# A change to a kernel

A Trainium2 kernel in Tile for eight cores. Each change is traced through the code before it is run; then its result is given, and at the end why.

## The inputs

From the reference program:

~~~python
D_MODEL = 1024
BATCH = 1
SEQ = 512
DEPTH = 2
N_MIXERS = 2
N_NSA_LAYERS = (DEPTH + 1) // 2
N_DIFF_LAYERS = DEPTH // 2
EPS = 1e-6
ROPE_THETA = 500000.0
ROT_FRACTION_DIV = 4
D_FF = 4 * D_MODEL
NEG_INF = -1e30
BIG = 1e9
NSA_HEAD_DIM = 64
NSA_HEADS = D_MODEL // NSA_HEAD_DIM
NSA_KV_GROUPS = 4
NSA_HPG = NSA_HEADS // NSA_KV_GROUPS
CMP_BLOCK = 32
CMP_STRIDE = 16
CMP_HIDDEN = 4 * NSA_HEAD_DIM
SLC_BLOCK = 64
SLC_TOPK = 16
WINDOW = 512
NSA_Q_BLOCK = 32
NSA_KV_WIDTH = NSA_KV_GROUPS * NSA_HEAD_DIM
NSA_IN_SPLITS = [NSA_HEADS * NSA_HEAD_DIM] + [NSA_KV_WIDTH] * 6 + [NSA_HEADS * 3]
NSA_IN_WIDTH = sum(NSA_IN_SPLITS)
DIFF_HEAD_DIM = 64
DIFF_HEADS = D_MODEL // (2 * DIFF_HEAD_DIM)
DIFF_IN_WIDTH = 3 * D_MODEL
ATTN_Q_BLOCK = 128
kernel_name = "hybrid_nsa_diffattn_sqrelu"
_drawn_inputs = setup_float32
def setup_float32(seed: int = 0) -> dict:
    key = jax.random.key(0)
    ks = list(jax.random.split(key, 24))
    nrm = lambda k, shape, s: jax.random.normal(k, shape, jnp.float32) * s
    LA, LB, hd = N_NSA_LAYERS, N_DIFF_LAYERS, NSA_HEAD_DIM
    return {
        "x": nrm(ks[0], (BATCH, SEQ, D_MODEL), 1.0),
        "attn_norm_g": 1.0 + nrm(ks[1], (DEPTH, D_MODEL), 0.02),
        "mlp_norm_g": 1.0 + nrm(ks[2], (DEPTH, D_MODEL), 0.02),
        "nsa_w_in": nrm(ks[3], (LA, D_MODEL, NSA_IN_WIDTH), D_MODEL ** -0.5),
        "nsa_ck_pos": nrm(ks[4], (LA, CMP_BLOCK, hd), 0.1),
        "nsa_ck_w1": nrm(ks[5], (LA, CMP_BLOCK * hd, CMP_HIDDEN), (CMP_BLOCK * hd) ** -0.5),
        "nsa_ck_w2": nrm(ks[6], (LA, CMP_HIDDEN, hd), CMP_HIDDEN ** -0.5),
        "nsa_cv_pos": nrm(ks[7], (LA, CMP_BLOCK, hd), 0.1),
        "nsa_cv_w1": nrm(ks[8], (LA, CMP_BLOCK * hd, CMP_HIDDEN), (CMP_BLOCK * hd) ** -0.5),
        "nsa_cv_w2": nrm(ks[9], (LA, CMP_HIDDEN, hd), CMP_HIDDEN ** -0.5),
        "nsa_w_out": nrm(ks[10], (LA, D_MODEL, D_MODEL), D_MODEL ** -0.5),
        "diff_w_in": nrm(ks[11], (LB, D_MODEL, DIFF_IN_WIDTH), D_MODEL ** -0.5),
        "diff_lq1": nrm(ks[12], (LB, DIFF_HEAD_DIM), 0.1),
        "diff_lk1": nrm(ks[13], (LB, DIFF_HEAD_DIM), 0.1),
        "diff_lq2": nrm(ks[14], (LB, DIFF_HEAD_DIM), 0.1),
        "diff_lk2": nrm(ks[15], (LB, DIFF_HEAD_DIM), 0.1),
        "diff_subln_g": 1.0 + nrm(ks[16], (LB, 2 * DIFF_HEAD_DIM), 0.02),
        "diff_w_out": nrm(ks[17], (LB, D_MODEL, D_MODEL), D_MODEL ** -0.5),
        "mlp_w_up": nrm(ks[18], (DEPTH, D_MODEL, D_FF), D_MODEL ** -0.5),
        "mlp_w_down": nrm(ks[19], (DEPTH, D_FF, D_MODEL), D_FF ** -0.5),
        "final_norm_g": 1.0 + nrm(ks[20], (D_MODEL,), 0.02),
    }
def setup_float32(seed=0):
    import zlib
    import numpy as np
    out = dict(_drawn_inputs(seed))
    spreads = {}
    factors = {'attn_norm_g': 4.751,
     'nsa_ck_pos': 8.0,
     'diff_lq1': 2.945,
     'diff_lq2': 200.0,
     'diff_lk2': 2.707,
     'diff_subln_g': 78.694,
     'final_norm_g': 25.757}
    for name, (base, spread) in spreads.items():
        noise = np.random.default_rng([zlib.crc32(name.encode()), seed]).standard_normal(out[name].shape)
        drawn = base * np.exp(spread * noise) if base else spread * noise
        out[name] = __import__('jax').numpy.asarray(drawn.astype(out[name].dtype))
    for name, factor in factors.items():
        out[name] = (out[name] * factor).astype(out[name].dtype)
    return out
def setup_inputs():
    return {k: jnp.asarray(v).astype(jnp.bfloat16) for k, v in setup_float32(0).items()}
~~~

## The kernel

This version passes the check below. Parts that the changes do not touch are left out, as marked.

~~~python
import math
import numpy as np
import ml_dtypes
from concourse import mybir, bass
from concourse.kernels.custom_comms.mesh import tile_mesh_allgather_device, tile_mesh_alltoall_device
AF = mybir.ActivationFunctionType
ALU = mybir.AluOpType
AX = mybir.AxisListType
BF = mybir.dt.bfloat16
F32 = mybir.dt.float32
F16 = mybir.dt.float16
G8 = [list(range(8))]
EPS = 1e-6
P = 128
NCMP = 31
LINIT = 0.8 - 0.6 * math.exp(-0.3 * 1)
def input_shard_spec():
    ax = ("core_a", "core_b", "hbm")
    return {"mlp_w_up": (None, None, ax), "mlp_w_down": (None, ax, None)}
def _rope_np(pos):
    inv = 1.0 / (500000.0 ** (np.arange(0, 16, 2, dtype=np.float32) / 16))
    ang = pos.astype(np.float32)[:, None] * inv[None, :].astype(np.float32)
    return np.cos(ang).T, np.sin(ang).T
def _tables(pos):
    c, s = _rope_np(pos)
    n = len(pos)
    C = np.ones((128, n), np.float32)
    S = np.zeros((128, n), np.float32)
    for b in (0, 64):
        C[b:b + 8] = c
        C[b + 8:b + 16] = c
        S[b:b + 8] = s
        S[b + 8:b + 16] = s
    return C, S
def _consts():
    I = np.eye(128, dtype=np.float32)
# ... lines 37 to 41 left out
    def dup(M, lo):
        o = np.zeros((128, 128), np.float32)
        blk = M[lo:lo + 64, lo:lo + 64]
        o[lo:lo + 64, 0:64] = blk
        o[lo:lo + 64, 64:128] = blk
        return o
    ones = np.ones((128, 128), np.float32)
    k = np.arange(128)
# ... lines 50 to 61 left out
    C, S = _tables(np.arange(512))
# ... lines 63 to 75 left out
    b16 = ("I", "maskq", "maskT", "ones", "NI", "cmq", "cmT")
    return [[(k, d[k]) for k in h16], [(k, d[k]) for k in b16]]
def kernel(tc, ins, outs):
    nc = tc.nc
# ... lines 80 to 82 left out
    for ti, (pl, npd) in enumerate(zip(parts, (np.float16, ml_dtypes.bfloat16))):
        offs, o = {}, 0
        for nm, a in pl:
            offs[nm] = (o, a.shape[1])
            o += a.shape[1]
        tabs.append((offs, o, nc.inline_tensor(np.concatenate([a for _, a in pl], 1).astype(npd), name=f"ktab{ti}")))
    import contextlib
    es = contextlib.ExitStack()
    with es:
        cp = es.enter_context(tc.sbuf_pool(name="cp", bufs=1))
        wp = es.enter_context(tc.sbuf_pool(name="wp", bufs=1))
        ap = es.enter_context(tc.sbuf_pool(name="ap", bufs=1))
        tp = es.enter_context(tc.sbuf_pool(name="tp", bufs=2))
        ps = es.enter_context(tc.psum_pool(name="ps", bufs=1))
        def mm(shape, dt=F32):
            return ps.tile(shape, dt, name="mm", tag="mm", bufs=4)
        def sc():
            return ps.tile([P, 512], F32, name="sc", tag="sc", bufs=4)
        ET = mybir.EngineType
# ... lines 102 to 106 left out
        xo = cp.tile([64, 1024], BF, name="xo")
        nc.sync.dma_start(out=xo[:], in_=x[0].rearrange("(c t) f -> c t f", c=2)[:, bass.ds(pid * 32, 32), :])
        csts = [cp.tile([P, tabs[ti][1]], dt, name=f"cst{ti}") for ti, dt in ((0, F16), (1, BF))]
        gbc = wp.tile([64, 1024], BF, name="gbc")
        nc.scalar.dma_start(out=gbc[:], in_=ins["attn_norm_g"][0:1, :].to_broadcast([64, 1024]))
        csplit = 6 * 128
        nc.sync.dma_start(out=csts[0][:, 0:csplit], in_=tabs[0][2][:, 0:csplit])
        def K(nm, ti=1):
            o, w = tabs[ti][0][nm]
            return csts[ti][:, o:o + w]
        def H(nm):
            return K(nm, 0)
        w_in = ins["nsa_w_in"][0].rearrange("(k p) c -> p k c", p=P)
        wq = wp.tile([P, 8, 128], BF, name="wq")
        wkv = wp.tile([P, 8, 3, 128], BF, name="wkv")
        wg = wp.tile([P, 8, 32], BF, name="wg")
# ... lines 123 to 125 left out
        def load_kv(i):
            s_, h_ = place[i]
            nc.sync.dma_start(out=wkv[:, :, s_, h_ * 64:(h_ + 1) * 64],
                              in_=w_in[:, :, bass.ds(grp * 64 + (1024 + 256 * i), 64)])
# ... lines 130 to 133 left out
        gb = cp.tile([P, 5, 8], F32, name="gb")
        gnat = cp.tile([64, 1024], BF, name="gnat")
        posn = cp.tile([32, 128], BF, name="posn")
        w1 = wp.tile([P, 32, 256], BF, name="w1", tag="w1")
        w2k = wp.tile([P, 2, 2, 64], BF, name="w2k")
        w2v = wp.tile([P, 2, 64], BF, name="w2v")
# ... lines 140 to 158 left out
        def bg_load(dst, src):
            i_ = nc.sync.dma_start(out=dst, in_=src)
            if len(queued) >= 2:
                tc.add_manual_dep(i_.ins, queued[-2].ins.name, mybir.DependencyInfo(mybir.DependencyClass.Sync, mybir.DependencyReason.SCHED_ONLY),
                                  reason="bounded outstanding loads")
            queued.append(i_)
        def bg_loads():
            for h in range(4):
                load_o(0, h)
            for h in range(2):
                load_up(0, h)
            for h in range(2):
                load_dn(0, h)
        def loads_1(i, src):
            if i == 0:
                load_after(wd[:, 0, 0, 0:1], src)
                for i in range(3):
                    bg_load(wd[:, :, i, :], dw[:, :, bass.ds(pid * 128 + 1024 * i, 128)])
                load_lam()
            elif i == 1:
                load_after(wo[1][:, 0, 0:1], src)
                for h in range(3):
                    load_o(1, h)
            elif i == 2:
                load_after(wo[1][:, 6, 0:1], src)
                load_o(1, 3)
                load_up(1, 0)
                load_up(1, 1)
            else:
                load_after(wdn[1][:, 0, 0:1], src)
                load_dn(1, 0)
                load_dn(1, 1)
        def load_lam():
            for i, nm in enumerate(("diff_lq1", "diff_lk1", "diff_lq2", "diff_lk2")):
                nc.sync.dma_start(out=lv[:, i, :], in_=ins[nm][0:1, :].to_broadcast([P, 64]))
            nc.sync.dma_start(out=gsub[:], in_=ins["diff_subln_g"][0].rearrange("(p o) -> p o", o=1))
        def load_after(ap, src):
            nc.vector.tensor_copy(ap, src)
        wo, wup, wdn = [], [], []
        for l in range(2):
            wo.append(wp.tile([P, 8, 1024], BF, name=f"wo{l}", tag="w1" if l else "wo0"))
            wup.append(wp.tile([P, 8, 512], BF, name=f"wup{l}"))
            wdn.append(wp.tile([P, 4, 1024], BF, name=f"wdn{l}"))
        wd = wp.tile([P, 8, 3, 128], BF, name="wd")
        def load_o(l, h):
            src = ins["nsa_w_out" if l == 0 else "diff_w_out"][0].rearrange("(k p) c -> p k c", p=P)
            ks = slice(h * 2, h * 2 + 2)
            bg_load(wo[l][:, ks], src[:, ks])
        def load_up(l, h):
            ks = slice(h * 4, h * 4 + 4)
            bg_load(wup[l][:, ks], ins["mlp_w_up"][l].rearrange("(k p) c -> p k c", p=P)[:, ks])
        def load_dn(l, h):
            ks = slice(h * 2, h * 2 + 2)
            bg_load(wdn[l][:, ks], ins["mlp_w_down"][l].rearrange("(k p) c -> p k c", p=P)[:, ks])
        dw = ins["diff_w_in"][0].rearrange("(k p) c -> p k c", p=P)
        lv = cp.tile([P, 4, 64], BF, name="lv")
        gsub = cp.tile([P, 1], BF, name="gsub")
        I = K("I")
        I16 = H("I")
        ones = K("ones")
        NI = K("NI")
        cmq = K("cmq").rearrange("p (q n) -> p q n", q=4)
        zz = cp.tile([P, 512], BF, name="zz")
        nc.vector.memset(zz[:], 0.0)
        def warm(n):
            w_ = mm([P, 512])
            for i in range(n):
                nc.tensor.matmul(w_[:], zz[:, 0:128], zz[:], start=True, stop=True)
        epst = cp.tile([P, 1], F32, name="epst")
        nc.vector.memset(epst[:], EPS)
        qT = ap.tile([P, 512], F16, name="qT")
        ksT = ap.tile([P, 512], F16, name="ksT")
        kwT = ap.tile([P, 512], F16, name="kwT")
        kvp = [ap.tile([P, 32, 16], F16, name=f"kvp{i}") for i in range(2)]
        vsb = ap.tile([P, 4, 2, 65], F16, name="vsb")
        nc.gpsimd.memset(vsb[:], 1.0)
        esg = ap.tile([P, 4, 6], F32, name="esg")
        kcT = ap.tile([P, 32], F16, name="kcT")
        vcs = ap.tile([32, 65], F16, name="vcs")
        nc.gpsimd.memset(vcs[:], 1.0)
        qT1 = ap.tile([P, 512], F16, name="qT1")
        kT1 = ap.tile([P, 512], F16, name="kT1")
        v1 = ap.tile([P, 4, 129], F16, name="v1")
        nc.gpsimd.memset(v1[:], 1.0)
        posT = cp.tile([P, 32], BF, name="posT")
        def rstd_of(dst, ss, n, eps):
            l_ = tp.tile(list(dst.shape), F32, name="lnv")
            nc.scalar.activation(l_[:], ss, AF.Ln, bias=eps, scale=1.0 / n)
            nc.scalar.activation(dst, l_[:], AF.Exp, scale=-0.5)
        def a2a(c, src, dst):
            tile_mesh_alltoall_device(tc, dst, src, replica_groups=G8, stream=f"s{c}")
        def ag(c, src, dst):
            tile_mesh_allgather_device(tc, dst, src, "R p f -> S p R f", replica_groups=G8, stream=f"s{c}")
        ha0 = []
        def stage0():
            warm(16)
            ss = tp.tile([64, 1], F32, name="ss0", bufs=1)
            junk = gnat
            s2 = tp.tile([64, 1], F32, name="ss1", bufs=1)
            nc.scalar.activation(junk[:, 0:544], xo[:, 0:544], AF.Square, accum_out=ss[:])
            nc.vector.scalar_tensor_tensor(junk[:, 544:], xo[:, 544:], 1.0, xo[:, 544:], ALU.mult, ALU.mult, accum_out=s2[:])
            nc.vector.tensor_scalar(s2[:], s2[:], 1.0 / 1024, EPS, ALU.mult, ALU.add)
            r = tp.tile([64, 1], F32, name="r0", bufs=1)
            rstd_of(r[:], ss[:], 1024, s2[:])
            hn = tp.tile([64, 1024], F16, name="hn", bufs=1)
            for f in range(2):
                fs = slice(f * 512, (f + 1) * 512)
                nc.vector.scalar_tensor_tensor(hn[:, fs], xo[:, fs], r[:], gbc[:, fs], ALU.mult, ALU.mult)
            pt = mm([P, 8, 64], F16)
            for ft in range(8):
                nc.tensor.transpose(pt[:, ft, :], hn[:, ft * 128:(ft + 1) * 128], I16[0:64, 0:64])
            warm(12)
            for c in range(2):
                hs = tp.tile([P, 8, 32], F16, name=f"hs{c}", bufs=1)
                eng = nc.vector.tensor_copy if c == 0 else nc.scalar.copy
                eng(hs[:], pt[:, :, c * 32:(c + 1) * 32])
                h_ = ap.tile([P, 8, 256], F16, name=f"hx{c}", tag=f"rx{c}", bufs=2)
                ag(c, hs[:].rearrange("p f t -> p (f t)"), h_[:])
                ha0.append(h_)
            h1 = hs[0:1].rearrange("p f t -> p (f t)")
            for dst, n in ((wkv[0:1, 0, 2, :], 128), (wkv[0:1, 0, 0, :], 128), (wg[0:1, 0, 0:1], 1), (posn[0:1, :], 128),
                           (csts[1][0:1, csplit1 - 1:csplit1 + 1], 2), (w2k[0:1, 0, :, 0], 2), (w2v[0:1, 0, 0:1], 1)):
                load_after(dst, h1[:, 0:n])
            load_after(w1[:, 0, 0:1], hs[:, 0, 0:1])
            load_after(gnat[0:5, 0:1], hs[0:5, 0, 0:1])
            loads_b()
            bg_loads()
        def rope_ab(src, cs, n, Ct="C", St="S"):
            a = tp.tile([P, 256], F16, name="ra")
            b = tp.tile([P, 256], F16, name="rb")
            nc.vector.tensor_tensor(a[:, 0:n], src, H(Ct)[:, cs:cs + n], ALU.mult)
            nc.vector.tensor_tensor(b[:, 0:n], src, H(St)[:, cs:cs + n], ALU.mult)
            return a, b
        def rope_mm(dst, a, b, Im, Rm, n):
            nc.tensor.matmul(dst, Im, a[:, 0:n], start=True, stop=False)
            nc.tensor.matmul(dst, Rm, b[:, 0:n], start=False, stop=True)
        def proj(lhs, ha, m=P):
            hv = ha[:].rearrange("p r (f t) -> p r f t", t=32)
            p_ = mm([P, 256])
            for k in range(8):
                nc.tensor.matmul(p_[0:m], lhs(k), hv[:, :, k, :], start=(k == 0), stop=(k == 7))
            return p_
        def proj0(c, early=False):
            cs = c * 256
            ha = ha0[c]
            def kvc():
                cpj = proj(lambda k: wkv[:, k, 0, :], ha)
                if c == 0:
                    posx()
                for i in range(2):
                    nc.vector.tensor_tensor(kvp[i][:, c * 16:(c + 1) * 16, :], cpj[:].rearrange("p (n j) -> p n j", j=16),
                                            posT[:, i * 16:(i + 1) * 16].unsqueeze(1).to_broadcast([P, 16, 16]), ALU.add)
            if early:
                kvc()
                yield
            qp = proj(lambda k: wq[:, k, :], ha)
            qa, qb = rope_ab(qp[:], cs, 256)
            yield
            kp = proj(lambda k: wkv[:, k, 1, :], ha)
            ka, kb = rope_ab(kp[:], cs, 256)
            q2 = mm([P, 256])
            rope_mm(q2[:], qa, qb, I16, H("R"), 256)
            nc.scalar.copy(qT[:, cs:cs + 256], q2[:])
            yield
            vp = proj(lambda k: wkv[:, k, 2, :], ha)
            vt = tp.tile([P, 256], F16, name="vt")
            nc.scalar.copy(vt[:], vp[:])
            k2 = mm([P, 2, 256])
            rope_mm(k2[:, 0, :], ka, kb, H("DIs"), H("DRs"), 256)
            rope_mm(k2[:, 1, :], ka, kb, H("DIw"), H("DRw"), 256)
            nc.scalar.copy(ksT[:, cs:cs + 256], k2[:, 0, :])
            nc.vector.tensor_copy(kwT[:, cs:cs + 256], k2[:, 1, :])
            yield
            if not early:
                kvc()
            vq = mm([P, 2, 128], F16)
            for t in range(2):
                nc.tensor.transpose(vq[:, t, :], vt[:, t * 128:(t + 1) * 128], I16)
            nc.scalar.copy(vsb[:, 2 * c:2 * c + 2, :, 0:64], vq[:].rearrange("p t (b d) -> p t b d", b=2))
            yield
            gp = mm([P, 256])
            hv = ha[:].rearrange("p r (f t) -> p r f t", t=32)
            for k in range(8):
                j = k % 4 * 32
                nc.tensor.matmul(gp[j:j + 32], wg[:, k, :], hv[:, :, k, :], start=(k < 4), stop=(k >= 4))
            z = tp.tile([P, 256], F16, name="z")
            nc.vector.tensor_copy(z[:], gp[:])
            yield
            gt = mm([P, 2, 8])
            for t in range(2):
                nc.tensor.matmul(gt[:, t, :], z[:, t * 128:(t + 1) * 128], H("SEL"), start=True, stop=True)
            eg = esg[:, 2 * c:2 * c + 2, :]
            nc.vector.tensor_scalar(eg, gt[:, :, 0:6], -1.0, 80.0, ALU.mult, ALU.min)
            nc.scalar.activation(eg, eg, AF.Exp)
            yield
        def consts():
            gps = mm([P, 8, 8], BF)
            for ft in range(8):
                nc.tensor.transpose(gps[:, ft, 0:5], gnat[0:5, ft * 128:(ft + 1) * 128], I[0:5, 0:5])
            nc.vector.tensor_copy(gb[:].rearrange("p g f -> p f g"), gps[:, :, 0:5])
            xp = mm([P, 8, 64], BF)
            for ft in range(8):
                nc.tensor.transpose(xp[:, ft, :], xo[:, ft * 128:(ft + 1) * 128], I[0:64, 0:64])
            for c in range(2):
                nc.scalar.copy(v8(xT[c]), xp[:, :, c * 32:(c + 1) * 32])
        def posx():
            pps = mm([P, 32], BF)
            nc.tensor.transpose(pps[:], posn[:], I[0:32, 0:32])
            nc.vector.tensor_copy(posT[:], pps[:])
        lam = cp.tile([P, 4], F32, name="lam")
        gsc = cp.tile([P, 1], F32, name="gsc")
        def lamx():
            lsum = cp.tile([P, 2], F32, name="lsum")
            lj = cp.tile([P, 64], F32, name="lj")
            for i in range(2):
                nc.vector.tensor_tensor(lj[:], lv[:, 2 * i, :], lv[:, 2 * i + 1, :], ALU.mult)
                nc.vector.reduce_sum(lsum[:, i:i + 1], lj[:], axis=AX.X)
            lex = cp.tile([P, 2], F32, name="lex")
            nc.scalar.activation(lex[:], lsum[:], AF.Exp)
            nc.vector.tensor_tensor(lam[:, 0:1], lex[:, 0:1], lex[:, 1:2], ALU.subtract)
            nc.vector.tensor_scalar(lam[:, 1:2], lam[:, 0:1], LINIT, -1.0, ALU.add, ALU.mult)
            nc.vector.tensor_scalar(gsc[:], gsub[:], 1.0 - LINIT, None, ALU.mult)
        def compress():
            hk = mm([P, 2, 32])
            hv = mm([P, 2, 32])
            for hf in range(2):
                for j in range(32):
                    src = kvp[0][:, 0:31, j] if j < 16 else kvp[1][:, 1:32, j - 16]
                    for (lo, dst) in ((0, hk), (64, hv)):
                        nc.tensor.matmul(dst[:, hf, 0:31], w1[lo:lo + 64, j, hf * 128:(hf + 1) * 128],
                                         src[lo:lo + 64], start=(j == 0), stop=(j == 31))
            X = tp.tile([P, 2, 2, 31], F32, name="gx", bufs=1)
            Y = tp.tile([P, 2, 2, 31], F32, name="gy", bufs=1)
            g = tp.tile([P, 2, 2, 31], F16, name="gk", bufs=1)
            nc.scalar.activation(Y[:, 0], hk[:, :, 0:31], AF.Square)
            nc.scalar.activation(Y[:, 1], hv[:, :, 0:31], AF.Square)
            nc.vector.tensor_copy(X[:, 0], hk[:, :, 0:31])
            nc.vector.tensor_copy(X[:, 1], hv[:, :, 0:31])
            fl = lambda t: t[:].rearrange("p a b n -> p (a b n)")
            X_, Y_ = fl(X), fl(Y)
            nc.vector.tensor_scalar(Y_, Y_, 0.044715, 1.0, ALU.mult, ALU.add)
            nc.vector.tensor_tensor(Y_, Y_, X_, ALU.mult)
            nc.vector.tensor_scalar(Y_, Y_, -2.0 * math.sqrt(2.0 / math.pi), 40.0, ALU.mult, ALU.min)
            yield
            nc.scalar.activation(Y_, Y_, AF.Exp)
            nc.scalar.activation(Y_, Y_, AF.Ln, bias=1.0)
            nc.scalar.activation(Y_, Y_, AF.Exp, scale=-1.0)
            yield
            nc.vector.tensor_tensor(fl(g), X_, Y_, ALU.mult)
            yield
            kc = mm([P, 32])
            for hf in range(2):
                nc.tensor.matmul(kc[:, 0:31], w2k[:, hf, :, :].rearrange("p a d -> p (a d)"), g[:, 0, hf, :],
                                 start=(hf == 0), stop=(hf == 1))
            a, b = rope_ab(kc[:, 0:31], 0, 31, "Cc", "Sc")
            vc = mm([32, 64])
            for hf in range(2):
                nc.tensor.matmul(vc[0:31, :], g[:, 1, hf, :], w2v[:, hf, :], start=(hf == 0), stop=(hf == 1))
            nc.scalar.copy(vcs[0:31, 0:64], vc[0:31, :])
            yield
            kc2 = mm([P, 32])
            rope_mm(kc2[:, 0:31], a, b, I16, H("R"), 31)
            nc.vector.tensor_copy(kcT[:, 0:31], kc2[:, 0:31])
            yield
        def S1(q_, k_, qt):
# ... lines 424 to 430 left out
            for h in range(2):
                lo = h * 64
                nc.tensor.matmul(s[h][:, (nk - 1) * 128:nk * 128], q_[lo:lo + 64, qs], k_[lo:lo + 64, qs], start=True, stop=False)
            for h in range(2):
                nc.tensor.matmul(s[h][:, (nk - 1) * 128:nk * 128], I, K("maskq"), start=False, stop=True)
            mx = tp.tile([P, 2], F32, name="mx", bufs=3)
            dg = tp.tile([P, 2, 128], BF, name="dg", bufs=3)
            for h in range(2):
                nc.vector.reduce_max(mx[:, h:h + 1], s[h][:, 0:nk * 128], axis=AX.X)
                nc.vector.tensor_scalar(dg[:, h, :], NI, mx[:, h:h + 1], None, ALU.mult)
            return dg
        def S2(q_, k_, dg, qt):
            nk = qt + 1
            s = [sc(), sc()]
            qs = slice(qt * 128, (qt + 1) * 128)
            pT = tp.tile([P, 2, 512], F16, name="pT", bufs=3)
            for kt in range(nk):
                ks = slice(kt * 128, (kt + 1) * 128)
                for h in range(2):
                    lo = h * 64
                    nc.tensor.matmul(s[h][:, ks], k_[lo:lo + 64, ks], q_[lo:lo + 64, qs], start=(kt == 0), stop=False)
            ks = slice((nk - 1) * 128, nk * 128)
            for h in range(2):
                nc.tensor.matmul(s[h][:, ks], I, K("maskT"), start=False, stop=False)
            for h in range(2):
                nc.tensor.matmul(s[h][:, 0:nk * 128].rearrange("p (k q) -> p k q", q=128), ones,
                                 dg[:, h, :].unsqueeze(1).to_broadcast([P, nk, 128]), start=False, stop=True)
                nc.scalar.activation(pT[:, h, 0:nk * 128], s[h][:, 0:nk * 128], AF.Exp, scale=0.125)
            return pT
        oT = [ap.tile([P, 256], F16, name=f"oT{c}") for c in range(2)]
        osw = [ap.tile([P, 4, 64], F16, name=f"osw{q}") for q in range(4)]
        def scale_o(dst, o, nq, egs):
            den = tp.tile([P, 4], F32, name="den")
            nc.vector.tensor_scalar(den[:], o[:, :, 64], 1e-30, None, ALU.max)
            d2 = den[:].rearrange("p (a h) -> p a h", h=2)
            for a_, eg in enumerate(egs):
                nc.vector.scalar_tensor_tensor(d2[:, a_, :], eg, 1.0, d2[:, a_, :], ALU.add, ALU.mult)
            nc.vector.reciprocal(den[:], den[:])
            nc.vector.tensor_tensor(dst, o[:, :, 0:64], den[:].unsqueeze(2).to_broadcast([P, 4, 64]), ALU.mult)
        def gate(qt, i):
            return esg[:, qt, :].rearrange("p (h b) -> p b h", b=3)[:, i, :]
        def attn_sw(qts):
            us = [(qt, b) for qt in qts for b in range(2)]
            n = len(us)
            ngs, pts, os_ = {}, {}, {}
            kk = (ksT, kwT)
            for i in range(n + 2):
                if i < n:
                    qt, b = us[i]
                    ngs[i] = S1(qT, kk[b], qt)
                if 1 <= i <= n:
                    qt, b = us[i - 1]
                    pts[i - 1] = S2(qT, kk[b], ngs[i - 1], qt)
                if i >= 2:
                    qt, b = us[i - 2]
                    if b == 0:
                        os_[qt] = mm([P, 4, 65])
                    o = os_[qt]
                    for h in range(2):
                        for kt in range(qt + 1):
                            nc.tensor.matmul(o[:, b * 2 + h, :], pts[i - 2][:, h, kt * 128:(kt + 1) * 128], vsb[:, kt, b, :], start=(kt == 0), stop=(kt == qt))
                    if b == 1:
                        scale_o(osw[qt][:], o, 2, [gate(qt, 1), gate(qt, 2)])
                yield
        def attn_cmp(c):
            cs = slice(c * 256, (c + 1) * 256)
            s = [sc(), sc()]
            for q in range(2):
                qs = slice((2 * c + q) * 128, (2 * c + q + 1) * 128)
                for h in range(2):
                    lo = h * 64
                    nc.tensor.matmul(s[h][:, q * 32:q * 32 + 31], qT[lo:lo + 64, qs], kcT[lo:lo + 64, 0:31], start=True, stop=False)
                for h in range(2):
                    nc.tensor.matmul(s[h][:, q * 32:q * 32 + 31], I, cmq[:, 2 * c + q, 0:31], start=False, stop=True)
            mx = tp.tile([P, 2, 2], F32, name="mxc", bufs=1)
            dg = tp.tile([P, 2, 256], BF, name="dgc", bufs=1)
            for h in range(2):
                nc.vector.reduce_max(mx[:, h, :], s[h][:, 0:64].rearrange("p (q n) -> p q n", n=32)[:, :, 0:31], axis=AX.X)
                for q in range(2):
                    nc.vector.tensor_scalar(dg[:, h, q * 128:(q + 1) * 128], NI, mx[:, h, q:q + 1], None, ALU.mult)
            yield
            s = [sc(), sc()]
            for h in range(2):
                lo = h * 64
                nc.tensor.matmul(s[h][0:31, 0:256], kcT[lo:lo + 64, 0:31], qT[lo:lo + 64, cs], start=True, stop=False)
            for h in range(2):
                lo = h * 64
                nc.tensor.matmul(s[h][0:31, 0:256], I[lo:lo + 64, lo:lo + 31], K("cmT")[lo:lo + 64, cs], start=False, stop=False)
            for h in range(2):
                nc.tensor.matmul(s[h][0:31, 0:256], ones[:, 0:31], dg[:, h, :], start=False, stop=True)
            pc = tp.tile([32, 2, 256], F16, name="pc")
            for h in range(2):
                nc.scalar.activation(pc[0:31, h, :], s[h][0:31, 0:256], AF.Exp, scale=0.125)
            yield
            o = mm([P, 4, 65])
            for q in range(2):
                for h in range(2):
                    nc.tensor.matmul(o[:, q * 2 + h, :], pc[0:31, h, q * 128:(q + 1) * 128], vcs[0:31, :], start=True, stop=True)
            oc = tp.tile([P, 4, 64], F16, name="oc")
            scale_o(oc[:], o, 2, [gate(2 * c, 0), gate(2 * c + 1, 0)])
            yield
            op_ = mm([P, 256])
            for q in range(2):
                ow = osw[2 * c + q]
                for i, src in enumerate((ow[:, 0:2, :], ow[:, 2:4, :], oc[:, 2 * q:2 * q + 2, :])):
                    nc.tensor.matmul(op_[:, q * 128:(q + 1) * 128], src.rearrange("p h d -> p (h d)"), I16, start=(i == 0), stop=(i == 2))
            nc.scalar.copy(oT[c][:], op_[:])
            yield
        def a2a_o(l, c, src):
            r = ap.tile([P, 8, 32], F16, name=f"or{l}{c}")
            a2a(c, src[:].rearrange("p (s t) -> p s t", s=8), r[:])
            return r
        xT = [ap.tile([P, 256], BF, name=f"xT{c}") for c in range(2)]
        v8 = lambda t: t[:].rearrange("p (f t) -> p f t", t=32)
        def outproj(l, c, orr, xres, res):
            z = mm([P, 256])
            for k in range(8):
                if k == 4:
                    yield
                for j in range(4):
                    nc.tensor.matmul(z[j * 32:(j + 1) * 32], orr[:, k, :], wo[l][:, k, j * 256:(j + 1) * 256], start=(k == 0), stop=(k == 7))
            zs = tp.tile([P, 256], F16, name="zs")
            nc.scalar.copy(zs[:], z[:])
            yield
            zt = mm([P, 2, 128], F16)
            for i in range(2):
                nc.tensor.transpose(zt[:, i, :], zs[:, i * 128:(i + 1) * 128], I16)
            xr = ap.tile([P, 256], F32, name=f"xr{l}{c}")
            q4 = lambda t: t[:].rearrange("p (j i t) -> p i j t", i=2, t=32)
            nc.vector.tensor_tensor(q4(xr), zt[:].rearrange("p i (j t) -> p i j t", t=32), q4(xres), ALU.add)
            xg = gmul(xr, 2 + l, BF, "xg")
            xa = ap.tile([P, 8, 256], BF, name=f"xa{l}{c}", tag=f"rx{c}", bufs=2)
            ag(c, xg[:], xa[:])
            if l == 0 and c == 0:
                loads_1(1, xg[:, 0:1])
            sq = square(xr)
            res += [xr, xa]
            yield
            p_ = sumsq(sq)
            r2 = ap.tile([P, 32], F32, name=f"r2{l}{c}")
            nc.vector.tensor_scalar(r2[:], p_[:], 1.0 / 1024, EPS, ALU.mult, ALU.add)
            nc.vector.reciprocal(r2[:], r2[:])
            res.append(r2)
            yield
        def square(xr):
            sq = tp.tile([P, 256], BF, name="sq", bufs=3)
            nc.scalar.activation(sq[:], xr[:], AF.Square)
            return sq
        def sumsq(sq):
            p_ = mm([P, 32])
            for ft in range(8):
                nc.tensor.matmul(p_[:], ones, sq[:, ft * 32:(ft + 1) * 32], start=(ft == 0), stop=(ft == 7))
            return p_
        def gmul(xr, gi, dt, name):
            xg = tp.tile([P, 256], dt, name=name)
            nc.vector.tensor_tensor(v8(xg), v8(xr), gb[:, gi, :].unsqueeze(2).to_broadcast([P, 8, 32]), ALU.mult)
            return xg
        def up(l, c, xa, res):
            xv = xa[:].rearrange("p r (f t) -> p r f t", t=32)
            uT = ap.tile([P, 4, 256], BF, name=f"uT{l}{c}", tag=f"uT{c}")
            res.append(uT)
            for ff in range(4):
                up_ = mm([P, 256])
                for k in range(8):
                    nc.tensor.matmul(up_[:], wup[l][:, k, ff * 128:(ff + 1) * 128], xv[:, :, k, :], start=(k == 0), stop=(k == 7))
                u = tp.tile([P, 256], F32, name="u")
                nc.scalar.activation(u[:], up_[:], AF.Relu)
                nc.vector.tensor_tensor(uT[:, ff, :], u[:], up_[:], ALU.mult)
                yield
        def down_tile(l, ft, uT, dst, e):
            yp = mm([P, 256])
            for k in range(4):
                nc.tensor.matmul(yp[:], wdn[l][:, k, ft * 128:(ft + 1) * 128], uT[:, k, :], start=(k == 0), stop=(k == 3))
            (nc.vector.tensor_copy if e else nc.scalar.copy)(dst, yp[:].rearrange("p (s t) -> p s t", t=32))
        def down(l, c, uT, res):
            ys = ap.tile([P, 8, 8, 32], BF, name=f"ys{l}{c}", tag=f"ys{c}")
            for f2 in range(4):
                for fi in range(2):
                    ft = f2 * 2 + fi
                    down_tile(l, ft, uT, ys[:, :, ft, :], fi)
                yield
            yr = ap.tile([P, 8, 256], BF, name=f"yr{l}{c}", tag=f"yr{c}")
            a2a(c, ys[:].rearrange("p s f t -> p s (f t)"), yr[:])
            if l == 0 and c == 0:
                loads_1(3, ys[:, 0, 0, 0:1])
            res.append(yr)
        def mlp_sum(l, c, yr, r2, xr):
            sp = mm([P, 256])
            for r in range(8):
                nc.tensor.matmul(sp[:], I, yr[:, r, :], start=(r == 0), stop=(r == 7))
            t = tp.tile([P, 256], F32, name="yt")
            nc.vector.tensor_tensor(v8(t), sp[:].rearrange("p (f t) -> p f t", t=32), r2[:].unsqueeze(1).to_broadcast([P, 8, 32]), ALU.mult)
            x2 = ap.tile([P, 256], F32, name=f"x2{l}{c}")
            nc.vector.tensor_tensor(x2[:], t[:], xr[:], ALU.add)
            return x2
        def normed(xr, gi, name, dt, out, perm=False):
            sq = square(xr)
            xg = gmul(xr, gi, F32, "xgf")
            yield
            p_ = sumsq(sq)
            r = tp.tile([P, 32], F32, name="rn")
            rstd_of(r[:], p_[:], 1024, epst[:])
            h = tp.tile([P, 256], dt, name=name)
            if perm:
                hv_ = h[:].rearrange("p (i f t) -> p f i t", i=2, t=32)
                xv_ = xg[:].rearrange("p (f i t) -> p f i t", i=2, t=32)
                for i in range(2):
                    nc.vector.tensor_tensor(hv_[:, :, i], xv_[:, :, i], r[:].unsqueeze(1).to_broadcast([P, 4, 32]), ALU.mult)
            else:
                nc.vector.tensor_tensor(v8(h), v8(xg), r[:].unsqueeze(1).to_broadcast([P, 8, 32]), ALU.mult)
            out.append(h)
        def h1x(c, x2, res):
            o = []
            yield from normed(x2, 1, "h1", F16, o)
            ha = ap.tile([P, 8, 256], F16, name=f"ha{c}", tag=f"rx{c}", bufs=2)
            ag(c, o[0][:], ha[:])
            res.append(ha)
            yield
        def proj1(c, ha):
            cs = c * 256
            ab_ = []
            for i in range(2):
                qp = proj(lambda k: wd[:, k, i, :], ha)
                ab_.append(rope_ab(qp[:], cs, 256))
                yield
            vp = proj(lambda k: wd[:, k, 2, :], ha)
            vt = tp.tile([P, 256], F16, name="vt")
            nc.scalar.copy(vt[:], vp[:])
            for i, dst in ((0, qT1), (1, kT1)):
                q2 = mm([P, 256])
                rope_mm(q2[:], *ab_[i], I16, H("R"), 256)
                (nc.scalar.copy if i == 0 else nc.vector.tensor_copy)(dst[:, cs:cs + 256], q2[:])
            yield
            vq = mm([P, 2, 128], F16)
            for t in range(2):
                nc.tensor.transpose(vq[:, t, :], vt[:, t * 128:(t + 1) * 128], I16)
            nc.vector.tensor_copy(v1[:, 2 * c:2 * c + 2, 0:128], vq[:])
            yield
        oT1 = [ap.tile([P, 256], F16, name=f"oT1{c}") for c in range(2)]
        def attn1(c):
            us = [2 * c, 2 * c + 1]
            n = 2
            ngs, pts, on_ = {}, {}, {}
            for i in range(n + 3):
                if i < n:
                    ngs[i] = S1(qT1, kT1, us[i])
                if 1 <= i <= n:
                    pts[i - 1] = S2(qT1, kT1, ngs[i - 1], us[i - 1])
                if 2 <= i < n + 2:
                    qt = us[i - 2]
                    pT = pts[i - 2]
                    o = mm([P, 2, 129])
                    for h in range(2):
                        for kt in range(qt + 1):
                            nc.tensor.matmul(o[:, h, :], pT[:, h, kt * 128:(kt + 1) * 128], v1[:, kt, :], start=(kt == 0), stop=(kt == qt))
                    rd = tp.tile([P, 2], F32, name="rd")
                    nc.vector.reciprocal(rd[:, 1:2], o[:, 1, 128:129])
                    nc.vector.scalar_tensor_tensor(rd[:, 0:1], rd[:, 1:2], o[:, 0, 128:129], lam[:, 1:2], ALU.mult, ALU.mult)
                    o1s = tp.tile([P, 128], F32, name="t1")
                    nc.vector.tensor_scalar(o1s[:], o[:, 1, 0:128], rd[:, 0:1], None, ALU.mult)
                    od = tp.tile([P, 128], F32, name="od")
                    nc.vector.tensor_tensor(od[:], o[:, 0, 0:128], o1s[:], ALU.add)
                    junk = tp.tile([P, 128], F32, name="junk2")
                    ss = tp.tile([P, 1], F32, name="ss2")
                    nc.scalar.activation(junk[:], od[:], AF.Square, accum_out=ss[:])
                    ed = tp.tile([P, 2], F32, name="ed")
                    nc.vector.tensor_copy(ed[:, 0:1], o[:, 0, 128:129])
                    nc.vector.scalar_tensor_tensor(ed[:, 1:2], ed[:, 0:1], EPS, ed[:, 0:1], ALU.mult, ALU.mult)
                    r = tp.tile([P, 1], F32, name="r2d")
                    rstd_of(r[:], ss[:], 128, ed[:, 1:2])
                    on = tp.tile([P, 128], F16, name="on")
                    nc.vector.tensor_scalar(on[:], od[:], r[:], None, ALU.mult)
                    on_[qt] = on
                if i >= 3:
                    qt = us[i - 3]
                    op_ = mm([P, 128], F16)
                    nc.tensor.transpose(op_[:], on_[qt][:], I16)
                    nc.vector.tensor_scalar(oT1[c][:, (qt % 2) * 128:(qt % 2 + 1) * 128], op_[:], gsc[:], None, ALU.mult)
                yield
        I32 = cp.tile([P, P], F32, name="I32")
        def down_halves(l, c, uT, res):
            for i in range(2):
                ys = ap.tile([P, 8, 4, 32], BF, name=f"yh{c}{i}")
                for g in range(2):
                    for fi in range(2):
                        down_tile(l, 2 * (2 * g + fi) + i, uT, ys[:, :, 2 * g + fi, :], fi)
                    if g == 1:
                        yr = ap.tile([P, 8, 128], BF, name=f"yrh{c}{i}")
                        a2a(c ^ i, ys[:].rearrange("p s f t -> p s (f t)"), yr[:])
                        res.append(yr)
                    yield
        def final(c, yr, r2, xr):
            sqs, xgs = [], []
            v4 = lambda t: t[:].rearrange("p (f t) -> p f t", t=32)
            xv = xr[:].rearrange("p (f i t) -> p i f t", i=2, t=32)
            gv = gb[:, 4, :].rearrange("p (f i) -> p i f", i=2)
            for i in range(2):
                sp = mm([P, 128])
                for r in range(8):
                    nc.tensor.matmul(sp[:], I, yr[i][:, r, :], start=(r == 0), stop=(r == 7))
                t = tp.tile([P, 256], F32, name="yt")[:, 0:128]
                nc.vector.tensor_tensor(v4(t), sp[:].rearrange("p (f t) -> p f t", t=32), r2[:].unsqueeze(1).to_broadcast([P, 4, 32]), ALU.mult)
                nc.vector.tensor_tensor(v4(t), v4(t), xv[:, i], ALU.add)
                sq = tp.tile([P, 4, 4, 32], BF, name="sq4")
                t_ = [v4(t)[:, 2 * j:2 * j + 2].unsqueeze(2).to_broadcast([P, 2, 4, 32]) for j in range(2)]
                nc.scalar.activation(sq[:, 0:2], t_[0], AF.Square)
                nc.vector.tensor_tensor(sq[:, 2:4], t_[1], t_[1], ALU.mult)
                xg = tp.tile([P, 256], F32, name="xgf")[:, 0:128]
                nc.vector.tensor_tensor(v4(xg), v4(t), gv[:, i].unsqueeze(2).to_broadcast([P, 4, 32]), ALU.mult)
                sqs.append(sq)
                xgs.append(xg)
                yield
            pt = mm([P, 2, 128])
            nc.tensor.transpose(pt[:, 0, :], xgs[0][:], I32[:])
            p_ = mm([P, 1])
            for i in range(2):
                for f in range(4):
                    nc.tensor.matmul(p_[:], sqs[i][:, f].rearrange("p a t -> p (a t)"), ones[:, 0:1],
                                     start=(i + f == 0), stop=(i + f == 4))
            nc.tensor.transpose(pt[:, 1, :], xgs[1][:], I32[:])
            rn = tp.tile([P, 1], F32, name="rn4")
            rstd_of(rn[:], p_[:], 1024, epst[:])
            fo = tp.tile([P, 256], BF, name="fo")
            nc.vector.tensor_scalar(fo[:, 128:256], pt[:, 1, :], rn[:], None, ALU.mult)
            nc.scalar.activation(fo[:, 0:128], pt[:, 0, :], AF.Copy, scale=rn[:])
            nh = 1 + c
            for h in range(nh):
                oa = ap.tile([P, 8, 256], BF, name=f"oa{c}{h}", tag=f"rx{c}", bufs=2)
                hp = slice(h * 64, h * 64 + P // nh)
                ag(h if c else 2, fo[hp, :], oa[hp])
                for fl in range(2 * h, 2 * h + 4 // nh):
                    src = oa[fl * 32:(fl + 1) * 32]
                    dst = out[0, c * 256:(c + 1) * 256, fl * 256:(fl + 1) * 256].rearrange("(r t) d -> t r d", t=32)
                    eng = nc.scalar if c == 1 and fl % 2 else nc.sync
                    eng.dma_start(out=dst, in_=src)
            yield
        def drain(g):
            for _ in g:
                pass
        def weave(*gs):
            gs = list(gs)
            while gs:
                for g in list(gs):
                    try:
                        next(g)
                    except StopIteration:
                        gs.remove(g)
        A, B = 0, 1
        def seq(*items):
            for it in items:
                g, n = it if isinstance(it, tuple) else (it, 1)
                if callable(g):
                    g()
                    continue
                for _ in range(n):
                    next(g, None)
        ors = {}
        def send_o(l, c, src):
            ors[l, c] = a2a_o(l, c, src)
            if l == 0:
                loads_1(2 * c, src[:, 0:1])
        def finish(g, fn=None):
            drain(g)
            if fn:
                fn()
        W = lambda n: (lambda: warm(n))
        rA, rB, uA, uB, yA, yB = [], [], [], [], [], []
        hA, hB = [], []
        stage0()
        pA, pB, swA, swB, cA, cB = proj0(A), proj0(B, True), attn_sw([0, 1]), attn_sw([2, 3]), attn_cmp(A), attn_cmp(B)
        cp_ = compress()
        seq((pA, 4), swA, pA, pB, swA, pA, pB, swA, W(2), cp_, swA, cp_, cp_, pB, cp_, swA, cp_, W(1), swA, pB, cA,
            pB, pB, W(1), cA, consts, cA, swB, W(1), cA)
        drain(swA)
        drain(cA)
        send_o(0, A, oT[A])
        drain(pB)
        oA = outproj(0, A, ors[0, A], xT[A], rA)
        seq(swB, W(1), cB, swB, W(1), (oA, 2), W(1), oA, swB, cB, W(1), oA, cB, swB, W(2), swB, W(3))
        drain(swB)
        gA = up(0, A, rA[1], uA)
        seq(gA, cB, gA)
        drain(cB)
        send_o(0, B, oT[B])
        drain(gA)
        lamx()
        nc.vector.tensor_copy(I32[:], I)
        dA = down(0, A, uA[0], yA)
        oB = outproj(0, B, ors[0, B], xT[B], rB)
        seq(dA, (oB, 2), dA, oB, dA, oB, (dA, 4))
        gB = up(0, B, rB[1], uB)
        drain(gB)
        x2A = mlp_sum(0, A, yA[0], rA[2], rA[0])
        nA = h1x(A, x2A, hA)
        dB = down(0, B, uB[0], yB)
        seq(nA, dB, nA)
        drain(dB)
        pA = proj1(A, hA[0])
        seq(W(2), (pA, 2))
        x2B = mlp_sum(0, B, yB[0], rB[2], rB[0])
        nB = h1x(B, x2B, hB)
        a1A, a1B = attn1(A), attn1(B)
        seq(nB, pA, nB, pA, a1A, W(2), a1A, W(2), a1A, W(2))
        pB = proj1(B, hB[0])
        seq(pB, a1A, pB, pB, a1A)
        drain(a1A)
        send_o(1, A, oT1[A])
        seq(W(1))
        for t in (rA, rB, uA, uB, yA, yB):
            t.clear()
        oA = outproj(1, A, ors[1, A], x2A, rA)
        seq(pB)
        drain(pB)
        seq(a1B, (oA, 2), a1B, oA, a1B, oA, W(2))
        drain(oA)
        gA = up(1, A, rA[1], uA)
        seq(gA, gA, a1B, gA, gA)
        drain(a1B)
        send_o(1, B, oT1[B])
        dA = down_halves(1, A, uA[0], yA)
        oB = outproj(1, B, ors[1, B], x2B, rB)
        seq((dA, 2), (oB, 2), dA, oB, oB, dA)
        fA = final(A, yA, rA[2], rA[0])
        seq(fA)
        gB = up(1, B, rB[1], uB)
        drain(gB)
        dB = down_halves(1, B, uB[0], yB)
        seq(fA, (dB, 1), fA, (dB, 3))
        seq(W(4))
        fB = final(B, yB, rB[2], rB[0])
        seq(fB, W(3))
        drain(fB)
~~~

## The check

Each version is built for the chip and then run in the instruction-level simulator with its race detector on. The run must end, and the outputs must be finite and agree with the reference within bounds. A version can fail by a data race, a semaphore race, a deadlock, NaN or inf, wrong values, a read of memory that it has not written, or a refusal by the build. The simulator fills memory that was never written with NaN and refuses most reads of bytes that still belong to an earlier tile. Tile gives a tile its slot at its first write; tiles of one tag take their slots in the order in which the code first writes them, while other ready work may be reordered; a deadlock over slots is found when the kernel is built.

## Change 1, to the kernel above

~~~diff
--- before.py
+++ after.py
@@ -602,48 +602,32 @@
             for k in range(4):
                 nc.tensor.matmul(yp[:], wdn[l][:, k, ft * 128:(ft + 1) * 128], uT[:, k, :], start=(k == 0), stop=(k == 3))
             (nc.vector.tensor_copy if e else nc.scalar.copy)(dst, yp[:].rearrange("p (s t) -> p s t", t=32))
-        def down(l, c, uT, res):
-            ys = ap.tile([P, 8, 8, 32], BF, name=f"ys{l}{c}", tag=f"ys{c}")
-            for f2 in range(4):
-                for fi in range(2):
-                    ft = f2 * 2 + fi
-                    down_tile(l, ft, uT, ys[:, :, ft, :], fi)
+        iv = lambda t: t[:].rearrange("p (f i t) -> p i f t", i=2, t=32)
+        def half_sum(i, yr, r2, xr, dst):
+            sp = mm([P, 128])
+            for r in range(8):
+                nc.tensor.matmul(sp[:], I, yr[i][:, r, :], start=(r == 0), stop=(r == 7))
+            t = tp.tile([P, 256], F32, name="yt")[:, 0:128].rearrange("p (f t) -> p f t", t=32)
+            nc.vector.tensor_tensor(t, sp[:].rearrange("p (f t) -> p f t", t=32), r2[:].unsqueeze(1).to_broadcast([P, 4, 32]), ALU.mult)
+            nc.vector.tensor_tensor(dst, t, iv(xr)[:, i], ALU.add)
+        def h1x(c, yr, r2, xr, res, x2s):
+            x2 = ap.tile([P, 256], F32, name=f"x20{c}")
+            x2s[c] = x2
+            sq = tp.tile([P, 256], BF, name="sq", bufs=3)
+            xg = tp.tile([P, 256], F32, name="xgf")
+            gv = gb[:, 1, :].rearrange("p (f i) -> p i f", i=2)
+            for i in range(2):
+                half_sum(i, yr, r2, xr, iv(x2)[:, i])
+                nc.scalar.activation(iv(sq)[:, i], iv(x2)[:, i], AF.Square)
+                nc.vector.tensor_tensor(iv(xg)[:, i], iv(x2)[:, i], gv[:, i].unsqueeze(2).to_broadcast([P, 4, 32]), ALU.mult)
                 yield
-            yr = ap.tile([P, 8, 256], BF, name=f"yr{l}{c}", tag=f"yr{c}")
-            a2a(c, ys[:].rearrange("p s f t -> p s (f t)"), yr[:])
-            if l == 0 and c == 0:
-                loads_1(3, ys[:, 0, 0, 0:1])
-            res.append(yr)
-        def mlp_sum(l, c, yr, r2, xr):
-            sp = mm([P, 256])
-            for r in range(8):
-                nc.tensor.matmul(sp[:], I, yr[:, r, :], start=(r == 0), stop=(r == 7))
-            t = tp.tile([P, 256], F32, name="yt")
-            nc.vector.tensor_tensor(v8(t), sp[:].rearrange("p (f t) -> p f t", t=32), r2[:].unsqueeze(1).to_broadcast([P, 8, 32]), ALU.mult)
-            x2 = ap.tile([P, 256], F32, name=f"x2{l}{c}")
-            nc.vector.tensor_tensor(x2[:], t[:], xr[:], ALU.add)
-            return x2
-        def normed(xr, gi, name, dt, out, perm=False):
-            sq = square(xr)
-            xg = gmul(xr, gi, F32, "xgf")
-            yield
             p_ = sumsq(sq)
             r = tp.tile([P, 32], F32, name="rn")
             rstd_of(r[:], p_[:], 1024, epst[:])
-            h = tp.tile([P, 256], dt, name=name)
-            if perm:
-                hv_ = h[:].rearrange("p (i f t) -> p f i t", i=2, t=32)
-                xv_ = xg[:].rearrange("p (f i t) -> p f i t", i=2, t=32)
-                for i in range(2):
-                    nc.vector.tensor_tensor(hv_[:, :, i], xv_[:, :, i], r[:].unsqueeze(1).to_broadcast([P, 4, 32]), ALU.mult)
-            else:
-                nc.vector.tensor_tensor(v8(h), v8(xg), r[:].unsqueeze(1).to_broadcast([P, 8, 32]), ALU.mult)
-            out.append(h)
-        def h1x(c, x2, res):
-            o = []
-            yield from normed(x2, 1, "h1", F16, o)
+            h = tp.tile([P, 256], F16, name="h1")
+            nc.vector.tensor_tensor(v8(h), v8(xg), r[:].unsqueeze(1).to_broadcast([P, 8, 32]), ALU.mult)
             ha = ap.tile([P, 8, 256], F16, name=f"ha{c}", tag=f"rx{c}", bufs=2)
-            ag(c, o[0][:], ha[:])
+            ag(c, h[:], ha[:])
             res.append(ha)
             yield
         def proj1(c, ha):
@@ -710,14 +694,16 @@
         I32 = cp.tile([P, P], F32, name="I32")
         def down_halves(l, c, uT, res):
             for i in range(2):
-                ys = ap.tile([P, 8, 4, 32], BF, name=f"yh{c}{i}")
+                ys = ap.tile([P, 8, 4, 32], BF, name=f"yh{l}{c}{i}", tag=f"yh{c}{i}")
                 for g in range(2):
                     for fi in range(2):
                         down_tile(l, 2 * (2 * g + fi) + i, uT, ys[:, :, 2 * g + fi, :], fi)
                     if g == 1:
-                        yr = ap.tile([P, 8, 128], BF, name=f"yrh{c}{i}")
+                        yr = ap.tile([P, 8, 128], BF, name=f"yrh{l}{c}{i}", tag=f"yrh{c}{i}")
                         a2a(c ^ i, ys[:].rearrange("p s f t -> p s (f t)"), yr[:])
                         res.append(yr)
+                        if l == 0 and c == 0 and i == 1:
+                            loads_1(3, ys[:, 0, 0, 0:1])
                     yield
         def final(c, yr, r2, xr):
             sqs, xgs = [], []
@@ -799,38 +785,36 @@
         stage0()
         pA, pB, swA, swB, cA, cB = proj0(A), proj0(B, True), attn_sw([0, 1]), attn_sw([2, 3]), attn_cmp(A), attn_cmp(B)
         cp_ = compress()
-        seq((pA, 4), swA, pA, pB, swA, pA, pB, swA, W(2), cp_, swA, cp_, cp_, pB, cp_, swA, cp_, W(1), swA, pB, cA,
-            pB, pB, W(1), cA, consts, cA, swB, W(1), cA)
+        seq((pA, 4), swA, pA, pB, swA, pA, pB, swA, W(2), (cp_, 3), pB, cp_, swA, cp_, W(1), swA, pB, swA, cA,
+            pB, pB, W(1), cA, consts, cA, swB, W(2), cA)
         drain(swA)
         drain(cA)
         send_o(0, A, oT[A])
         drain(pB)
         oA = outproj(0, A, ors[0, A], xT[A], rA)
-        seq(swB, W(1), cB, swB, W(1), (oA, 2), W(1), oA, swB, cB, W(1), oA, cB, swB, W(2), swB, W(3))
+        seq(swB, W(1), cB, swB, W(1), (oA, 2), W(1), oA, swB, cB, W(1), oA, cB, swB, W(2))
+        gA = up(0, A, rA[1], uA)
+        seq(gA, swB, gA, cB)
         drain(swB)
-        gA = up(0, A, rA[1], uA)
-        seq(gA, cB, gA)
         drain(cB)
         send_o(0, B, oT[B])
-        drain(gA)
+        dA = down_halves(0, A, uA[0], yA)
+        oB = outproj(0, B, ors[0, B], xT[B], rB)
+        seq(gA, W(2), (oB, 2), gA, oB, dA, oB, (dA, 4))
         lamx()
         nc.vector.tensor_copy(I32[:], I)
-        dA = down(0, A, uA[0], yA)
-        oB = outproj(0, B, ors[0, B], xT[B], rB)
-        seq(dA, (oB, 2), dA, oB, dA, oB, (dA, 4))
         gB = up(0, B, rB[1], uB)
-        drain(gB)
-        x2A = mlp_sum(0, A, yA[0], rA[2], rA[0])
-        nA = h1x(A, x2A, hA)
-        dB = down(0, B, uB[0], yB)
-        seq(nA, dB, nA)
+        x2 = {}
+        nA = h1x(A, yA, rA[2], rA[0], hA, x2)
+        seq((gB, 3), nA, nA, gB, nA)
+        dB = down_halves(0, B, uB[0], yB)
         drain(dB)
         pA = proj1(A, hA[0])
-        seq(W(2), (pA, 2))
-        x2B = mlp_sum(0, B, yB[0], rB[2], rB[0])
-        nB = h1x(B, x2B, hB)
+        seq(W(1), (pA, 2))
+        nB = h1x(B, yB, rB[2], rB[0], hB, x2)
         a1A, a1B = attn1(A), attn1(B)
-        seq(nB, pA, nB, pA, a1A, W(2), a1A, W(2), a1A, W(2))
+        seq(nB, nB, pA, nB, pA, a1A, W(2), a1A, W(2), a1A, W(2))
+        x2A, x2B = x2[A], x2[B]
         pB = proj1(B, hB[0])
         seq(pB, a1A, pB, pB, a1A)
         drain(a1A)
~~~

### Trace

1. The diff, in order.
   - `down`, `mlp_sum` and `normed` are removed. With them go the tags `ys{c}` and `yr{c}`, and the eight-block a2a per half-batch.
   - `iv`, `half_sum` and a new `h1x` come in. They touch tags `mm`, `yt`, `sq`, `xgf`, `rn`, `lnv`, `h1`, `rx{c}` and the tile `x20{c}`.
   - `down_halves` gets names with `l`, tags `yh{c}{i}` and `yrh{c}{i}` shared by the layers, and the call `loads_1(3, ...)`.
   - The schedule at the end changes: the `swA`/`cp_`/`pB` order, `gA` earlier, `lamx` later, `down_halves` in layer 0, three-step `nA` and `nB`, and `x2A, x2B = x2[A], x2[B]`.

2. Removed names: does any caller remain? `down` and `mlp_sum` were called only in the layer 0 schedule, and `normed` only from `h1x`. All those calls are rewritten. `square`, `gmul` and `sumsq` remain for `outproj`. Nothing dangles.

3. Block indices of the halves. `down_tile(l, 2 * (2 * g + fi) + i, uT, ys[:, :, 2 * g + fi, :], fi)` gives, for i=0, ft 0,2,4,6 into f 0..3, and for i=1, ft 1,3,5,7. `iv` splits `(f i t)` with i=2, t=32 as [P,2,4,32], so `iv(x2)[:, i]` with f is feature block 2f+i. For i=1, f=3 that is block 7, columns 224..255. The residual `iv(xr)[:, i]` uses the same map. `gv` from `gb[:, 1, :]` as `(f i)` also picks 2f+i, and row 1 is the gain `normed(x2, 1, ...)` used. The layouts agree.

4. Are `sq` and `xg` whole before use? Trip i=0 writes the even blocks and i=1 the odd blocks; together these cover 8×32 = 256 columns. `sumsq(sq)` reads `sq[:, ft*32:(ft+1)*32]` only after both trips, and `v8(xg)` is read in natural order. The reads find written bytes only.

5. Legality in `half_sum`. `sp` is [P,128] fp32, 512 bytes, within one bank, and its eight matmuls start at r=0 and stop at r=7. `yr[i][:, r, :]` is [P,128]. VectorE takes `sp` from PSUM with `r2` broadcast from SBUF, so there is one PSUM tensor input, within the limit the Trainium skill's page "PSUM — Partial Sum Buffer" states. The second op is all SBUF. The Square activation goes from strided fp32 SBUF to strided bf16 SBUF, all at partition 0.

6. Generators: is anything consumed before it is appended? `up` appends `uT` on its first step, and `seq(gA, swB, gA, cB)` runs before `uA[0]` is read. Steps of `gA`: two there, two in `seq(gA, W(2), (oB, 2), gA, oB, dA, ...)`, so ff=3 is written before the first `dA`. `oA` steps 2+1+1 = 4 give `rA` three entries before `rA[1]`. `oB` steps 2+1+1 = 4 come before `rB[1]`. `dA` gets 1+4 steps against four yields, so it is finished and `yA` has two entries. All present.

7. `nA` and `nB`. `seq((gB, 3), nA, nA, gB, nA)` runs i=0, i=1, then the norm and `ag`; `hA[0]` exists for `proj1`. `gB` reaches its fourth step before `dB` is made. `drain(dB)` puts two entries in `yB`, then `nB` runs 1+1+1 and `hB[0]` exists for `pB`. `x2s[c] = x2` is set in the first step of each, so `x2[A]` and `x2[B]` resolve, and outside `h1x` they are read only in the two later `outproj(1, ...)`. Inside `h1x` the name `x2` is local, so the outer dictionary is not shadowed harmfully.

8. First attention block. `cp_` gets 3+1+1 = 5 steps, its five yields, so `kcT` is written before the first `cA`. `pB`'s first step (the early `kvc`) fills both `kvp` halves for c=1 before any `cp_`. `swA` gets six steps, now ending before `cA` begins; `osw[0]` and `osw[1]` exist at `cA` step 4. `pA` has six steps before `swA` step 4, so `esg` is there for `scale_o`.

9. Could the longer hold of an `mm` slot deadlock? `os_[0]` is first written in `swA` step 3 and released by `scale_o` in step 4. Between them now come one `warm` tile, `hk`, `hv`, `kp`, `q2`, `kc` and `vc`: seven first writes over four slots. The finishing matmuls need `pts[1]`, which step 3 made through `sc` tiles, `vsb` for kt=0 and `esg`. None needs a later `mm` slot. Each of the seven has its last access in the step that first writes it, so the three other slots rotate meanwhile. No cycle forms.

10. Other holds. `os_[1]` spans `pB` step 4 (`vp`, `k2`): two tiles. `os_[3]` spans `W(2)` and one `up_`: two tiles. `z` of `oB` lives inside `(oB, 2)` with nothing between. Tag `ra`, two slots: `qa` (pB step 2), `ka` (step 3), `a` (cp step 4). `a` takes the slot of `qa`, whose last reader `rope_mm(q2...)` is in pB step 3, already issued. No stall here depends on itself.

11. `swB` and `cB`. `swB` steps: one, then four in the next seq, then the sixth in `seq(gA, swB, gA, cB)`. `cB` step 4 reads `osw[2]` and `osw[3]`; the second is written by that sixth step, which precedes `cB`. The order is kept.

12. Shared tags across layers. `yh00` of layer 1 is first written after the layer 0 a2a that reads it, and `yrh00` of layer 1 after `half_sum` of layer 0 in code. Tile adds the slot release waits. Peers write `yrh` remotely, so is reuse safe? The `rx{c}` tiles are already remote destinations reused through a tag, and a layer 1 send follows from data each core has gathered after its own layer 0 reads. The handshake inside `tile_mesh_alltoall_device` is not printed, so this rests on Tile's dependency on the destination tile.

13. Streams. Layer 0 order on s1 after `stage0`: `send_o(0,B)` a2a, `oB` ag, A's second half, B's first half, `nB` ag. On s0, after the `oA` ag: A's first half, `nA` ag, B's second half, `send_o(1,A)`. Every core runs the same code, so the order is equal on all of them.

14. `loads_1(3, ys[:, 0, 0, 0:1])`: block 0 of `ys` at i=1 is written at g=0, fi=0, earlier in that trip. The target `wdn[1]` is filled before layer 1 `down_halves`, and `loads_1(2)` in `send_o(0, B)` still comes first. `lamx` runs before `attn1`, and its `lv` is loaded by `loads_1(0)`. `I32` is written before `final`.

15. Space falls: `ys{c}` and `yr{c}`, four tiles of 4096 bytes per partition, go, while the half tiles existed already under equal sizes.

16. Weighing: no step left a fault standing. The riskiest new access is the layer 1 a2a landing in a `yrh{c}{i}` slot that layer 0 `half_sum` reads. It is closed by `tag=f"yrh{c}{i}"`, whose release waits for those matmuls, with the unseen handshake as the remaining doubt. The forecast is that the version passes.

Verdict before the run: it passes the check (chance of passing: 85 in 100).

### Result

The version passed the check.

## Why change 1 passed

A near version read memory that it had not written, or went out of bounds:

~~~text
concourse.bass_interp.WorkerFailure: Worker process crashed during simulation: 1 (exit code 1), 2 (exit code 1), 3 (exit code 1), 4 (exit code 1), 5 (exit code 1), 6 (exit code 1), 7 (exit code 1), 8 (exit code 1)
Worker 1 raised RuntimeError: Attempt to read data for sbuf tensor osw1_169 (id: 48) accessed memory that's uninitialized
(The other workers' errors are in this exception's `raised`, and on stderr.)
~~~

From that version to this one:

~~~diff
--- before.py
+++ after.py
@@ -786,5 +786,5 @@
         pA, pB, swA, swB, cA, cB = proj0(A), proj0(B, True), attn_sw([0, 1]), attn_sw([2, 3]), attn_cmp(A), attn_cmp(B)
         cp_ = compress()
-        seq((pA, 4), swA, pA, pB, swA, pA, pB, swA, W(2), (cp_, 3), pB, cp_, swA, cp_, W(1), swA, pB, cA,
+        seq((pA, 4), swA, pA, pB, swA, pA, pB, swA, W(2), (cp_, 3), pB, cp_, swA, cp_, W(1), swA, pB, swA, cA,
             pB, pB, W(1), cA, consts, cA, swB, W(2), cA)
         drain(swA)
~~~

It holds because the last `swA` step still precedes the fourth `cA` step. `attn_sw([0, 1])` has four units and six steps. Step 4 (i=3) fills `osw[0]` and step 6 (i=5) fills `osw[1]`, through `scale_o(osw[qt][:], ...)`. The fourth step of `attn_cmp(A)` reads both at `ow = osw[2 * c + q]` with c=0.

The changed sequence has one `swA` after each of `(pA, 4)`, the first `pB`, the second `pB`, the fourth `cp_`, and `W(1)`. That makes five. The sixth is the `swA` in `pB, swA, cA`. The kernel before the change also gave six before its first `cA`.

The near version lacks only that sixth `swA`. Its four `cA` steps then run with five `swA` steps done, and `drain(swA)` comes after them. So the matmul on `osw[1]` stands in the code before its only write. The message names `osw1_169` as uninitialized, which is that tile; `osw[0]` was written in step 4 and is not named.

The deciding rule comes from the code order and the check's statement on unwritten memory: a read placed before the tile's first write has no producer to wait for.

On a chip. No chip run of this version is shown, and a pass in the simulator leaves that open.

The trace in hindsight. The forecast was right. Step 8 decided it: "`swA` gets six steps, now ending before `cA` begins", and `osw[0]` and `osw[1]` exist at `cA` step 4. It did not say that the sixth step alone fills `osw[1]`. Step 16 ranked the reused `yrh{c}{i}` slot as riskiest, while the near version failed at `osw[1]`. The counts in steps 6, 9 and 11 (four `oA` steps, seven `mm` tiles, five then one `swB` steps) recount the same. Step 12 rested on the handshake that is not printed; the pass settles that doubt for the simulator only.

To carry over. When a change reorders a hand-woven list of generator steps, count each generator's steps up to every read of a tile it fills, and find which numbered step holds that tile's first write; a later `drain` does not help an earlier read.
